# A change to a kernel

A Trainium2 kernel in raw Bass. Each change is traced through the code before it is run; then its result is given, and at the end why.

## The inputs

From the reference program:

~~~python
D_MODEL = 1024
BATCH = 1
SEQ = 256
DEPTH = 2
HEAD_DIM = 64
N_MIXERS = 2
DSW_GROUPS = ((128, 1), (512, 4), (2048, 16))
DSW_N_GROUPS = len(DSW_GROUPS)
DSW_HEADS_PER_GROUP = D_MODEL // (2 * HEAD_DIM)
DSW_HEADS = DSW_N_GROUPS * DSW_HEADS_PER_GROUP
DSW_OUT_WIDTH = DSW_HEADS_PER_GROUP * HEAD_DIM
MOBA_HEADS = D_MODEL // HEAD_DIM
MOBA_BLOCK = 256
MOBA_TOPK = 3
MOBA_Q_CHUNK = 32
D_FF = 4 * D_MODEL
REL_BUCKETS = 32
REL_MAX_DISTANCE = 2048
BIAS_HEADS = max(DSW_HEADS, MOBA_HEADS)
N_A_LAYERS = (DEPTH + 1) // 2
N_B_LAYERS = DEPTH // 2
EPS = 1e-6
NEG = -1e30
SCALE = HEAD_DIM ** -0.5
N_META = 16
N_Q_HEADS = 8
N_KV_HEADS = 2
GROUP = N_Q_HEADS // N_KV_HEADS
ATTN_WIDTH = N_Q_HEADS * HEAD_DIM
KV_WIDTH = N_KV_HEADS * HEAD_DIM
WINDOW = 128
BLOCK = 128
CONV_CH = D_MODEL // 2
CONV_WIDTH = 31
N_BUCKETS = 32
MAX_DISTANCE = 128
D_FF_2 = 2816
N_EXPERTS = 8
TOP_K = 2
D_EXPERT = 1408
N_DENSE = (DEPTH + 1) // 2
N_MOE = DEPTH // 2
ALPHA = (2 * DEPTH) ** 0.25
def setup_inputs(seed=0):
    out = dict(first_inputs(seed))
    for name, value in second_inputs(seed + 1).items():
        if name != "x":
            out[name + "_2"] = value
    return out
def setup_inputs(seed=0):
    import zlib
    import numpy as np
    out = dict(_drawn_inputs(seed))
    spreads = {}
    factors = {'norm_mix': 3.956,
     'a_q_gain': 8.0,
     'a_k_gain': 8.0,
     'b_q_gain': 8.0,
     'b_k_gain': 8.0,
     'conv_b_2': 4.421,
     'conv_ln_g_2': 6.049,
     'conv_ln_b_2': 8.0,
     'sinks_2': 8.0,
     'rel_bias_2': 2.677}
    for name, (base, spread) in spreads.items():
        noise = np.random.default_rng([zlib.crc32(name.encode()), seed]).standard_normal(out[name].shape)
        drawn = base * np.exp(spread * noise) if base else spread * noise
        out[name] = __import__('jax').numpy.asarray(drawn.astype(out[name].dtype))
    for name, factor in factors.items():
        out[name] = (out[name] * factor).astype(out[name].dtype)
    return out
~~~

## The kernel

This version passes the check below. Parts that the changes do not touch are left out, as marked.

~~~python
import math
from contextlib import ExitStack
import numpy as np
import concourse.bass as bass
from concourse import mybir
F32 = mybir.dt.float32
F32R = mybir.dt.float32r
I32 = mybir.dt.int32
ALU = mybir.AluOpType
ACT = mybir.ActivationFunctionType
AX = mybir.AxisListType.X
P = 128
D = 1024
KD = D // P
S = 256
M = 16
T = S + M
NEG = -1e30
EPS = 1e-6
LN_EPS = 1e-5
ALPHA = 4 ** 0.25
SCALE = 64 ** -0.5
UT = 16
# ... lines 24 to 27 left out
OFF = {}
_o = 0
for _n, _w in SMALL:
    OFF[_n] = _o
    _o += _w
NSMALL = _o
CONSTS = [("ident", 128), ("ones", 128), ("iota", 8), ("flip", 128)]
COFF = {}
# ... lines 36 to 40 left out
JB = 384
# ... lines 42 to 64 left out
class Tok:
    def __init__(self):
        self.sem, self.value, self.used, self.dma = None, None, False, False
class Queue:
    def __init__(self, sem):
        self.sem, self.ops = sem, []
    def __call__(self, after, method, *args, **kw):
        waits = []
        flatten(after, waits)
        for t in waits:
            t.used = True
        tok = Tok()
        self.ops.append((method, args, kw, waits, tok))
        return tok
    def count(self):
        n = 0
        for *_, tok in self.ops:
            if tok.used and not tok.dma:
                n += 1
                tok.sem, tok.value = self.sem, n
    def emit(self, eng):
        seen = {}
        for method, args, kw, waits, tok in self.ops:
            best = {}
            for t in waits:
                k = id(t.sem)
                if seen.get(k, 0) < t.value and best.get(k, (0, None))[0] < t.value:
                    best[k] = (t.value, t.sem)
            for k, (v, s) in best.items():
                eng.wait_ge(s, v)
# ... lines 95 to 98 left out
            if tok.dma:
                ins.then_inc(tok.sem, 16)
            elif tok.used:
                ins.then_inc(self.sem, 1)
# ... lines 103 to 110 left out
def model_kernel(nc, w_d, x_d, meta_d, small_d, const_d, look_d, tab1_d, tab2_d, out_d, upto=99):
    bias_d = nc.dram_tensor("bias_scratch", (56, JB), F32, kind="Internal").ap()
    ctx = ExitStack()
    with ctx:
        def sb(name, shape, dt=F32, st=ctx):
            return st.enter_context(nc.sbuf_tensor(name, shape, dt))
        def sem(name):
            return ctx.enter_context(nc.semaphore(name))
        NS, NW = 4, 3
        stg = [sb(f"stg{i}", [P, UT * P]) for i in range(NS)]
        WH = [sb(f"wh{i}", [P, UT * P], F32R) for i in range(NW)]
        WL = [sb(f"wl{i}", [P, UT * P], F32R) for i in range(NW)]
        RES = sb("res", [P, KD, T])
        XH = sb("xh", [P, KD, T], F32R)
        XL = sb("xl", [P, KD, T], F32R)
        XC = sb("xc", [P, KD, T])
        SQ = sb("sq", [P, KD, T])
        SM = sb("small", [P, NSMALL])
        CS = sb("consts", [P, NCONST])
        st6 = sb("st6", [P, 6, 64])
        DG = sb("dg", [P, 3, P])
        BC = sb("bc", [P, T])
        T1 = sb("tab1", [33, 24])
        T2 = sb("tab2", [33, 8])
        ident = CS[:, COFF["ident"]:COFF["ident"] + P]
# ... lines 136 to 138 left out
        banks = [ctx.enter_context(nc.psum_tensor(f"bank{i}", [P, 512], F32)) for i in range(8)]
        free = [None] * 8
        turn = [0]
        s_pe, s_act, s_dve, s_pool, s_sp = (sem(n) for n in ("s_pe", "s_act", "s_dve", "s_pool", "s_sp"))
        s_w = [sem(f"s_w{i}") for i in range(NS)]
        PE, AC, V, G, SP = Queue(s_pe), Queue(s_act), Queue(s_dve), Queue(s_pool), Queue(s_sp)
# ... lines 145 to 156 stand in the diff
            return i
        load_tok, split_tok, done_tok = [], [], []
        def load_unit():
            u = len(load_tok)
# ... lines 161 to 167 stand in the diff
                return
            while len(load_tok) <= u:
                load_unit()
            h, l, s = WH[u % NW], WL[u % NW], stg[u % NS]
            a = AC([load_tok[u], done_tok[u - NW] if u >= NW else None], nc.scalar.activation, h[:, :], s[:, :], ACT.Copy)
            b = V([a], nc.vector.tensor_tensor, l[:, :], s[:, :], h[:, :].bitcast(F32), ALU.subtract)
# ... lines 174 to 176 left out
        def tile_of(n):
            i = at[0]
            u, k = divmod(i, UT)
            if k == 0:
                while len(split_tok) < min(u + NW, N_UNITS):
                    split_unit()
            at[0] += n
            sl = slice(k * P, (k + n) * P)
            return WH[u % NW][:, sl], WL[u % NW][:, sl], split_tok[u]
        def tile_done(tok):
            if at[0] % UT == 0:
# ... lines 188 to 194 stand in the diff
                for kt in range(KT):
                    wh, wl, wt = tile_of(1)
                    first, last = kt == 0, kt == KT - 1
                    mm(out, wh, xh(kt), first, False, wt, free[b], xt(kt))
                    mm(out, wh, xl(kt), False, False)
# ... lines 200 to 224 stand in the diff
            return t
        tiles1 = [(16, 128), (144, 128)]
        tiles2 = [(16, 128), (144, 128), (0, 16)]
        def token_sums(src, kts, tiles, dst, after, scale, eps):
            b = bank()
            for i, (c, n) in enumerate(tiles):
                for kt in range(kts):
                    tok = mm(banks[b][0:n, i:i + 1], src[:, kt, c:c + n], ones[:, 0:1], kt == 0, kt == kts - 1,
                             after[kt], free[b])
            outs = []
            for n, lo, hi in ((128, 0, 2), (16, 2, 3)):
                if len(tiles) == 2 and lo == 2:
                    continue
                outs.append(V([tok], nc.vector.tensor_scalar, dst[0:n, lo:hi], banks[b][0:n, lo:hi], scale, eps, ALU.mult, ALU.add))
            free[b] = outs
            return outs
        def along_columns(col, tiles, dst, after, wait_dst):
# ... lines 242 to 247 left out
            free[b] = AC([tok, wait_dst], nc.scalar.activation, dst[:, lo:T], banks[b][:, lo:T], ACT.Copy)
            return free[b]
        dg_read = []
        def rms_input(gname, layer, after, xwait):
            xt, sq = [], []
            for kt in range(KD):
                g = small(gname, layer * 8 + kt)
                r = RES[:, kt, M:T]
                h = AC([after[kt], xwait], nc.scalar.activation, XH[:, kt, M:T], r, ACT.Copy, scale=g)
                l = V([h], nc.vector.scalar_tensor_tensor, XL[:, kt, M:T], r, g, XH[:, kt, M:T].bitcast(F32), ALU.mult, ALU.subtract)
# ... lines 258 to 289 stand in the diff
            lread, ptread, zread = [None, None], [None, None], [None, None]
            keep = {}
            outs = []
            def front(i, j):
                k = i % 2
                nq, nk = j["nq"], j["nk"]
                groups, col = [], 512
# ... lines 297 to 322 left out
                    xs.append(x)
                y = xs
                if j["sink"] is not None:
                    y = [xs, AC([t], nc.scalar.activation, z[0:nq, k, 6:7], j["sink"], ACT.Exp, bias=nm, scale=-1.0)]
                if not one:
# ... lines 328 to 339 stand in the diff
                    wide = ch[n0][1]
                    n1 = n0
                    while n1 < len(ch) and n1 < n0 + 4 and ch[n1][1] == wide:
# ... lines 343 to 373 stand in the diff
                b = bank()
                for i, (c, w) in enumerate(tiles):
                    tok = PE([after, free[b]], nc.tensor.transpose, banks[b][:, c:c + w], O[0:w, i, nt * P:(nt + 1) * P], ident[0:w, 0:w])
                lo = min(c for c, _ in tiles)
                h = AC([tok, xwait], nc.scalar.activation, XH[:, kt0 + nt, lo:T], banks[b][:, lo:T], ACT.Copy)
                l = V([h], nc.vector.tensor_tensor, XL[:, kt0 + nt, lo:T], banks[b][:, lo:T], XH[:, kt0 + nt, lo:T].bitcast(F32), ALU.subtract)
                free[b] = [l]
                xt.append([h, l])
            return xt
        xh_f = lambda kt: XH[:, kt, M:T]
        xl_f = lambda kt: XL[:, kt, M:T]
        xh_t = lambda kt, tt: XH[:, kt, M + tt * P:M + (tt + 1) * P]
        xl_t = lambda kt, tt: XL[:, kt, M + tt * P:M + (tt + 1) * P]
        def last(q):
            return q.ops[-1][-1]
        def everyone():
            return [last(q) for q in (PE, AC, V, G) if q.ops]
        res_after = [res_t] * KD
        def mixer(layer, NGR, HG, row0):
            nonlocal res_after
            st = ExitStack()
# ... lines 395 to 506 stand in the diff
            nonlocal res_after
            st = ExitStack()
            HH = sb(f"HH{layer}", [P, 32, S], F32R, st)
            HL = sb(f"HL{layer}", [P, 32, S], F32R, st)
            NR = 3
            tmp = [sb(f"ft{layer}{i}", [P, S], F32, st) for i in range(NR)]
            tm2 = [sb(f"fu{layer}{i}", [P, S], F32, st) for i in range(NR)]
            pend = everyone()
            xt, sq = rms_input("nffn", layer, res_after, pend)
# ... lines 516 to 540 left out
        phase_end = None
# ... lines 542 to 549 left out
        def layer_norm(X, kts, gname, bname, li, eps, after, wait, post):
# ... lines 551 to 553 left out
            mu = AC([tok, wait], nc.scalar.activation, BC[:, :], banks[b][:, 0:T], ACT.Copy, scale=1.0 / (kts * P))
            free[b] = mu
            sq, xc = [], []
            for kt in range(kts):
                c = V([mu, wait, after[kt]], nc.vector.tensor_tensor, XC[:, kt, :], X[:, kt, 0:T], BC[:, :], ALU.subtract)
                xc.append(c)
                sq.append(AC([c, wait], nc.scalar.activation, SQ[:, kt, :], XC[:, kt, :], ACT.Square))
# ... lines 561 to 564 left out
            out = []
            for kt in range(kts):
                y = V([bc, pe_sq], nc.vector.scalar_tensor_tensor, SQ[:, kt, :], XC[:, kt, :], small(gname, li * kts + kt), BC[:, :], ALU.mult, ALU.mult)
                out.append(post(kt, SQ[:, kt, :], small(bname, li * kts + kt), y))
            return out
# ... lines 570 to 578 stand in the diff
        xt = None
        if upto >= 5:
            pend = everyone()
            xt = layer_norm(RES, KD, "embg", "embb", 0, LN_EPS, res_after, pend, split_norm(RES, pend))
        xh_a = lambda kt: XH[:, kt, :]
        xl_a = lambda kt: XL[:, kt, :]
        def mix_layer(li, xt):
            st = ExitStack()
            pend = everyone()
            BW = sb(f"BW{li}", [P, 8, S], F32, st)
# ... lines 589 to 593 left out
            QT = sb(f"Q2{li}", [P, 4, T], F32, st)
            KT = sb(f"K2{li}", [P, T], F32, st)
            VF = sb(f"VF{li}", [P, T], F32, st)
            V2 = sb(f"V2{li}", [P, 3, P], F32, st)
            HC = sb(f"HC{li}", [P, 4, 30 + T], F32, st)
            AC4 = sb(f"CA{li}", [P, 4, T], F32, st)
            SG = sb(f"SG{li}", [P, 2, KD, T], F32, st)
            MH = sb(f"MH{li}", [P, KD, T], F32R, st)
            ML = sb(f"ML{li}", [P, KD, T], F32R, st)
            O = sb(f"O2{li}", [P, 3, 512], F32, st)
# ... lines 604 to 669 stand in the diff
                h = AC([r, xdone], nc.scalar.activation, XH[:, 4 + kt, :], XC[:, kt, :], ACT.Copy)
                l = V([h], nc.vector.tensor_tensor, XL[:, 4 + kt, :], XC[:, kt, :], XH[:, 4 + kt, :].bitcast(F32), ALU.subtract)
                return [h, l]
# ... lines 673 to 686 stand in the diff
            new = []
            def evac_o(nt, ps, tok):
                t = V([tok, xt[nt]], nc.vector.scalar_tensor_tensor, RES[:, nt, :], RES[:, nt, :], ALPHA, ps, ALU.mult, ALU.add)
                new.append(t)
                return t
            gemm(KD, KD, lambda kt: MH[:, kt, :], lambda kt: ML[:, kt, :], lambda kt: mt[kt], T, evac_o)
            st.close()
            pend = everyone()
# ... lines 695 to 697 left out
            def evac(i, ps, tok):
                nt, up = divmod(i, 2)
                k = nt % len(tmp)
                if not up:
                    t = AC([tok, rd[k], pend], nc.scalar.activation, tmp[k][:, 0:n], ps, ACT.Silu)
                    rd[k] = [t]
                    return t
                t = V([tok, rd[k]], nc.vector.tensor_tensor, tm2[k][:, 0:n], tmp[k][:, 0:n], ps, ALU.mult)
                h = AC([t, pend], nc.scalar.activation, HH[:, nt, 0:n], tm2[k][:, 0:n], ACT.Copy)
                l = V([h], nc.vector.tensor_tensor, HL[:, nt, 0:n], tm2[k][:, 0:n], HH[:, nt, 0:n].bitcast(F32), ALU.subtract)
                ht.append([h, l])
                rd[k] = [h, l]
                return t
# ... lines 711 to 719 left out
            def evac(nt, ps, tok):
                t = V([tok, xt[nt]], nc.vector.scalar_tensor_tensor, RES[:, nt, :], RES[:, nt, :], ALPHA, ps, ALU.mult, ALU.add)
                new.append(t)
                return t
# ... lines 724 to 727 left out
        def moe(xt):
# ... lines 729 to 733 left out
            CB = sb("CB", [P, 2, S], F32, st)
# ... lines 735 to 782 left out
                def evac(nt, ps, tok):
                    t = V([tok, cb, acc[nt], xt], nc.vector.tensor_tensor, XC[:, nt, M:T], ps, CB[:, k, :], ALU.mult)
                    acc[nt] = G([t, acc[nt]], nc.gpsimd.tensor_tensor, RES[:, nt, M:T], RES[:, nt, M:T], XC[:, nt, M:T], ALU.add)
                    cr.append(t)
                    return t
# ... lines 788 to 818 left out
        def _(eng):
            AC.emit(eng)
        @block.vector
        def _(eng):
            V.emit(eng)
        @block.tensor
        def _(eng):
            PE.emit(eng)
# ... lines 827 to 849 stand in the diff
        else:
            for e in range(8):
                parts += [paired_tiles(i["moe_w_gate_2"][0, e], i["moe_w_up_2"][0, e]), feature_tiles(i["moe_w_down_2"][0, e])]
    w = np.concatenate(parts)
    return np.ascontiguousarray(w.reshape(-1, UT, P, P).transpose(0, 2, 1, 3)).reshape(-1, P, UT * P)
# ... lines 855 to 864 left out
    return np.ascontiguousarray(np.concatenate(c, axis=1))
def layout(i):
    ident = np.eye(P, dtype=np.float32)
# ... lines 868 to 872 left out
            "small": small_params(i), "consts": consts, "look": lookups(),
# ... lines 874 to 885 left out
~~~

## The check

Each version is built for the chip and then run in the instruction-level simulator with its race detector on. The run must end, and the outputs must be finite and agree with the reference within bounds. A version can fail by a data race, a semaphore race, a deadlock, NaN or inf, wrong values, a read of memory that it has not written, or a refusal by the build. The simulator fills memory that was never written with NaN and refuses most reads of bytes that still belong to an earlier tile. The race detector takes semaphore waits and drains, with what follows from them, as order. Queue order serves between TensorE's matmuls and transposes, except in the row-tile case below; on another engine it does not order a compute instruction's write after an earlier compute instruction's read, whatever the distance. It also counts as data races, when nothing orders them, two engines on one PSUM bank and 32-partition quadrant, reads included; two matmuls from different row tiles of one tiling mode into one bank and quadrant; and two Pool instructions in which different Q7 cores both read or both write the same 16 partitions, the cores being counted from each operand's start partition. A wait on an engine's compute instruction covers its earlier compute instructions. Most reads of SBUF or PSUM bytes last written under another tensor's name are refused, padding included.

## Change 1, to the kernel above

~~~diff
--- before.py
+++ after.py
@@ -145,12 +145,14 @@
         block = ctx.enter_context(nc.Block())
         def small(name, i, n=1):
             return SM[:, OFF[name] + i:OFF[name] + i + n]
-        def start(dst, src, s, value, *after):
-            tok = SP(after, nc.sync.dma_start, dst, src)
+        def start(q, eng, dst, src, s, value, *after):
+            tok = q(after, eng.dma_start, dst, src)
             tok.sem, tok.value, tok.dma = s, value, True
             return tok
         def dma(dst, src, name, *after):
-            return start(dst, src, sem(name), 16, *after)
+            return start(SP, nc.sync, dst, src, sem(name), 16, *after)
+        def side_dma(dst, src, name, *after):
+            return start(G, nc.gpsimd, dst, src, sem(name), 16, *after)
         def bank():
             i = turn[0] % 8
             turn[0] += 1
@@ -161,7 +163,7 @@
             if u >= N_UNITS:
                 return
             after = split_tok[u - NS] if u >= NS else None
-            load_tok.append(start(stg[u % NS][:, :], w_d[u], s_w[u % NS], 16 * (u // NS + 1), after))
+            load_tok.append(start(SP, nc.sync, stg[u % NS][:, :], w_d[u], s_w[u % NS], 16 * (u // NS + 1), after))
         def split_unit():
             u = len(split_tok)
             if u >= N_UNITS:
@@ -188,7 +190,7 @@
                 done_tok.append(tok)
         def mm(out, a, b, start, stop, *after):
             return PE([*after], nc.tensor.matmul, out, a, b, start=start, stop=stop)
-        def gemm(KT, NT, xh, xl, xt, n, evac):
+        def gemm(KT, NT, xh, xl, xt, n, evac, pump=None):
             for nt in range(NT):
                 b = bank()
                 out = banks[b][:, 0:n]
@@ -200,25 +202,12 @@
                     tok = mm(out, wl, xh(kt), False, last)
                     tile_done(tok)
                 free[b] = evac(nt, out, tok)
-        def gemm_tok(KT, NG, xh, xl, xt, evac):
-            for g in range(NG):
-                bs = [bank(), bank()]
-                toks = [None, None]
-                for kt in range(KT):
-                    wh, wl, wt = tile_of(4)
-                    first, last = kt == 0, kt == KT - 1
-                    for tt in range(2):
-                        out = banks[bs[tt]][:, :]
-                        mm(out, xh(kt, tt), wh, first, False, wt, free[bs[tt]], xt(kt))
-                        mm(out, xl(kt, tt), wh, False, False)
-                        toks[tt] = mm(out, xh(kt, tt), wl, False, last)
-                    tile_done(toks[1])
-                for tt in range(2):
-                    free[bs[tt]] = evac(g, tt, banks[bs[tt]][:, :], toks[tt])
+                if pump is not None:
+                    pump(nt)
         def rsqrt(a, r, tmp, after):
             t = V([after], nc.vector.tensor_scalar, tmp.bitcast(I32), a.bitcast(I32), 1, None, ALU.logical_shift_right)
             t = V([t], nc.vector.tensor_scalar, r.bitcast(I32), tmp.bitcast(I32), -1.0, MAGIC, ALU.mult, ALU.add)
-            for _ in range(4):
+            for _ in range(3):
                 t = V([t], nc.vector.tensor_tensor, tmp, r, r, ALU.mult)
                 t = V([t], nc.vector.scalar_tensor_tensor, tmp, tmp, -0.5, a, ALU.mult, ALU.mult)
                 t = V([t], nc.vector.scalar_tensor_tensor, r, tmp, 1.5, r, ALU.add, ALU.mult)
@@ -258,32 +247,36 @@
                 xt.append([h, l])
                 sq.append(G([after[kt], xwait], nc.gpsimd.tensor_tensor, SQ[:, kt, M:T], r, r, ALU.mult))
             return xt, sq
+        res_t = dma(RES[:, :, M:T], x_d, "s_x")
+        after_s = dma(SM[:, :], small_d, "s_s")
         after_c = dma(CS[:, :], const_d, "s_c")
-        after_s = dma(SM[:, :], small_d, "s_s")
         first = ExitStack()
         LOOK = sb("look", [33, 6 * JB], F32, first)
-        lt = [dma(T1[:, :], tab1_d, "s_t1"), dma(T2[:, :], tab2_d, "s_t2"), dma(LOOK[:, :], look_d, "s_lk")]
-        res_t = dma(RES[:, :, M:T], x_d, "s_x")
-        meta_t = dma(RES[:, :, 0:M], meta_d, "s_m")
         base = [after_c, after_s]
         for q in (PE, AC, V, G):
             q(base, None)
         for _ in range(NW):
             split_unit()
+        dw_all = SM[:, OFF["dw"]:OFF["dw"] + 248]
+        prep = [V(base, nc.vector.tensor_scalar, small("gains", 2 * l), small("gains", 2 * l), SCALE, None, ALU.mult) for l in range(2)]
+        prep.append(V(base, nc.vector.tensor_scalar, dw_all, dw_all, 0.5, None, ALU.mult))
+        lt = [side_dma(T1[:, :], tab1_d, "s_t1"), side_dma(T2[:, :], tab2_d, "s_t2"), side_dma(LOOK[:, :], look_d, "s_lk")]
+        meta_t = side_dma(RES[:, :, 0:M], meta_d, "s_m")
         bias_t = []
-        for i, (tab, c0, n, row) in enumerate([(T1, 0, 8, 0), (T1, 8, 8, 8), (T1, 16, 8, 16), (T1, 0, 16, 24),
-                                               (T2, 0, 8, 40), (T2, 0, 8, 48)]):
-            b = bank()
-            tok = mm(banks[b][0:n, 0:JB], tab[0:33, c0:c0 + n], LOOK[:, i * JB:(i + 1) * JB], True, True, lt)
-            buf = sb(f"bb{i}", [16, JB], F32, first)
-            free[b] = AC([tok], nc.scalar.activation, buf[0:n, :], banks[b][0:n, 0:JB], ACT.Copy)
-            bias_t.append(dma(bias_d[row:row + n, :], buf[0:n, :], f"s_bw{i}", free[b]))
+        bufs = [sb(f"bb{i}", [16, JB], F32, first) for i in range(6)]
+        def prepare_bias():
+            for i, (tab, c0, n, row) in enumerate([(T1, 0, 8, 0), (T1, 8, 8, 8), (T1, 16, 8, 16), (T1, 0, 16, 24),
+                                                   (T2, 0, 8, 40), (T2, 0, 8, 48)]):
+                b = bank()
+                tok = mm(banks[b][0:n, 0:JB], tab[0:33, c0:c0 + n], LOOK[:, i * JB:(i + 1) * JB], True, True, lt, free[b])
+                buf = bufs[i]
+                free[b] = AC([tok], nc.scalar.activation, buf[0:n, :], banks[b][0:n, 0:JB], ACT.Copy)
+                bias_t.append(side_dma(bias_d[row:row + n, :], buf[0:n, :], f"s_bw{i}", free[b]))
         first.close()
         def toeplitz(dst, row, heads, at, n, rows, name, *after):
             src = bass.AP(bias_d.tensor, row * JB + at - (rows - 1), [[1, rows], [JB, heads], [1, n]])
-            return dma(dst, src, name, after)
-        def attention(jobs, st, NKmax, tag):
-            NCH = max(len(j["chunks"]) for j in jobs)
+            return side_dma(dst, src, name, after)
+        def attention(jobs, st, NKmax, NCH, tag):
             L = [sb(f"L{tag}{i}", [P, NKmax], F32, st) for i in range(2)]
             PT = [sb(f"PT{tag}{i}", [P, NCH, P], F32, st) for i in range(2)]
             z = sb(f"z{tag}", [P, 2, 8], F32, st)
@@ -328,12 +321,10 @@
                     y = V([y], nc.vector.tensor_tensor, r, z[0:nq, k, 5:6], z[0:nq, k, 6:7], ALU.add)
                 y = V([y], nc.vector.reciprocal, ri, r)
                 keep[i] = (xs, y)
-            def back(i, j):
+            def turn_over(i, j):
                 k = i % 2
-                nq = j["nq"]
-                x, y = keep.pop(i)
-                ri = z[0:nq, k, 4:5]
-                ch = j["chunks"]
+                nq, ch = j["nq"], j["chunks"]
+                x, y = keep[i]
                 pt = []
                 n0 = 0
                 while n0 < len(ch):
@@ -343,31 +334,38 @@
                         n1 += 1
                     b = bank()
                     for c in range(n0, n1):
-                        tok = PE([x, free[b]], nc.tensor.transpose, banks[b][0:wide, (c - n0) * P:(c - n0) * P + nq], L[k][0:nq, ch[c][0]:ch[c][0] + wide], ident[0:nq, 0:nq])
+                        tok = PE([x, free[b]], nc.tensor.transpose, banks[b][0:wide, (c - n0) * P:(c - n0) * P + nq],
+                                 L[k][0:nq, ch[c][0]:ch[c][0] + wide], ident[0:nq, 0:nq])
                     n = n1 - n0
                     if nq == P:
-                        cp = (PT[k][0:wide, n0:n1, :].rearrange("p a b -> p (a b)"), banks[b][0:wide, 0:n * P])
+                        dst, src = PT[k][0:wide, n0:n1, :].rearrange("p a b -> p (a b)"), banks[b][0:wide, 0:n * P]
                     else:
-                        cp = (PT[k][0:wide, n0, 0:nq], banks[b][0:wide, 0:nq])
+                        dst, src = PT[k][0:wide, n0, 0:nq], banks[b][0:wide, 0:nq]
                         assert n == 1
-                    free[b] = AC([tok, ptread[k]], nc.scalar.activation, cp[0], cp[1], ACT.Copy)
+                    free[b] = AC([tok, ptread[k]], nc.scalar.activation, dst, src, ACT.Copy)
                     pt.append(free[b])
                     n0 = n1
                 lread[k] = tok
+                keep[i] = (pt, y)
+            def values(i, j):
+                k = i % 2
+                nq, ch = j["nq"], j["chunks"]
+                pt, y = keep.pop(i)
                 b = bank()
                 for c, (_, wide, vap) in enumerate(ch):
                     tok = mm(banks[b][0:nq, 0:64], PT[k][0:wide, c, 0:nq], vap, c == 0, c == len(ch) - 1, pt, free[b], j["vafter"])
                 ptread[k] = tok
-                t = AC([tok, y], nc.scalar.activation, j["out"], banks[b][0:nq, 0:64], ACT.Copy, scale=ri)
-                free[b] = t
-                zread[k] = t
-                outs.append(t)
-            for i in range(len(jobs) + 1):
+                free[b] = AC([tok, y], nc.scalar.activation, j["out"], banks[b][0:nq, 0:64], ACT.Copy, scale=z[0:nq, k, 4:5])
+                zread[k] = free[b]
+                outs.append(free[b])
+            def step(i):
+                if i >= 2:
+                    values(i - 2, jobs[i - 2])
+                if 1 <= i <= len(jobs):
+                    turn_over(i - 1, jobs[i - 1])
                 if i < len(jobs):
                     front(i, jobs[i])
-                if i >= 1:
-                    back(i - 1, jobs[i - 1])
-            return outs, [lread, ptread]
+            return step, outs
         def to_features(O, NT, tiles, n, after, xwait, kt0=0):
             xt = []
             for nt in range(NT):
@@ -395,112 +393,132 @@
             nh = NGR * 8
             BT = sb(f"BT{layer}", [P, nh, S], F32, st)
             bt = []
-            if layer == 0:
-                for g in range(3):
-                    bt.append(toeplitz(BT[:, g * 8:(g + 1) * 8, :], row0 + g * 8, 8, 127, S, P, f"s_bt{layer}{g}", bias_t))
-            else:
-                bt.append(toeplitz(BT[:, :, :], row0, 16, 127, S, P, f"s_bt{layer}", bias_t, phase_end))
             QT = sb(f"QT{layer}", [P, 2, NGR * 4, S], F32, st)
             VT = sb(f"VT{layer}", [P, 2, NGR, 512], F32, st)
-            NO = HG
-            O = sb(f"O{layer}", [P, 2, NO * 64], F32, st)
+            O = sb(f"O{layer}", [P, 2, HG * 64], F32, st)
+            NK, NCH = (768, 6) if layer == 0 else (256, 2)
+            jobs, ready = [], []
+            step, outs = attention(jobs, st, NK, NCH, f"m{layer}")
             xt, sq = rms_input("nmix", layer, res_after, phase_end)
             stt = st6[:, 0, 0:2]
             rst = st6[:, 1, 0:2]
             rstd = []
-            def stats():
-                t = token_sums(SQ, KD, tiles1, stt, sq, 1.0 / D, EPS)
-                rstd.append(rsqrt(stt, rst, st6[:, 2, 0:2], t))
             ssq, rr, rtmp = st6[:, 3, :], st6[:, 4, :], st6[:, 5, :]
-            raw = [XC[:, :, :].rearrange("p a b -> p (a b)")[:, i * 512:(i + 1) * 512] for i in range(4)]
-            sqr = [SQ[:, :, :].rearrange("p a b -> p (a b)")[:, i * 512:(i + 1) * 512] for i in range(4)]
-            rawread, sqread = [None] * 4, [None] * 4
-            sums = {}
-            qk_done, v_done = [], []
-            sqfree = []
-            def evac(g, tt, ps, tok):
-                kind, gr = divmod(g, NGR)
-                if not rstd:
-                    stats()
-                    sqfree.append(last(PE))
+            flat = lambda b: b[:, :, :].rearrange("p a b -> p (a b)")
+            raw = [flat(XC)[:, i * 256:(i + 1) * 256] for i in range(8)]
+            sqr = [flat(SQ)[:, i * 256:(i + 1) * 256] for i in range(8)]
+            rawread, sqread = [None] * 8, [None] * 8
+            ssread = [None, None]
+            sums, pend = [], []
+            done = [0]
+            def evac(kind, g, half, tt, ps, tok, turn):
                 if kind == 2:
-                    t = AC([tok, rstd, bt], nc.scalar.activation, VT[:, tt, gr, :], ps, ACT.Copy, scale=rst[:, tt:tt + 1])
-                    v_done.append(t)
+                    t = AC([tok, rstd, bt], nc.scalar.activation, VT[:, tt, g, half * 256:(half + 1) * 256], ps, ACT.Copy,
+                           scale=rst[:, tt:tt + 1])
+                    ready.append(t)
                     return t
-                i = (g % 2) * 2 + tt
+                i = turn * 4 + kind * 2 + tt
                 a = AC([tok, rstd, rawread[i]], nc.scalar.activation, raw[i], ps, ACT.Copy, scale=rst[:, tt:tt + 1])
-                q = G([a, sqread[i], sq, rstd], nc.gpsimd.tensor_tensor, sqr[i], raw[i], raw[i], ALU.mult)
-                so = (g % 2) * 16 + tt * 8
-                r = V([q, sums.get(g - 2)], nc.vector.reduce_sum, ssq[:, so:so + 8], sqr[i].rearrange("p (h d) -> p h d", h=8), AX)
+                q = G([a, sqread[i], rstd], nc.gpsimd.tensor_tensor, sqr[i], raw[i], raw[i], ALU.mult)
+                so = turn * 16 + kind * 8 + tt * 4
+                r = V([q, ssread[turn]], nc.vector.reduce_sum, ssq[:, so:so + 4], sqr[i].rearrange("p (h d) -> p h d", h=4), AX)
                 sqread[i] = r
-                sums.setdefault(g, []).append(r)
-                if tt == 1:
-                    o = (g % 2) * 16
-                    t = V([sums[g]], nc.vector.tensor_scalar, ssq[:, o:o + 16], ssq[:, o:o + 16], 1.0 / 64, EPS, ALU.mult, ALU.add)
-                    t = rsqrt(ssq[:, o:o + 16], rr[:, o:o + 16], rtmp[:, o:o + 16], t)
-                    for t2 in range(2):
-                        j = (g % 2) * 2 + t2
-                        rb = rr[:, o + t2 * 8:o + t2 * 8 + 8].unsqueeze(2).to_broadcast([P, 8, 64])
-                        n = V([t], nc.vector.tensor_tensor, raw[j].rearrange("p (h d) -> p h d", h=8), raw[j].rearrange("p (h d) -> p h d", h=8), rb, ALU.mult)
-                        sums[g].append(n)
-                        pend.append((kind, gr, t2, j, n))
+                sums.append(r)
                 return a
-            pend = []
-            gain = small("gains", 2 * layer, 2)
+            def head_norms(g, half, turn):
+                o = turn * 16
+                t = V([sums], nc.vector.tensor_scalar, ssq[:, o:o + 16], ssq[:, o:o + 16], 1.0 / 64, EPS, ALU.mult, ALU.add)
+                t = rsqrt(ssq[:, o:o + 16], rr[:, o:o + 16], rtmp[:, o:o + 16], t)
+                sums.clear()
+                ns = []
+                for kind in range(2):
+                    for tt in range(2):
+                        i = turn * 4 + kind * 2 + tt
+                        v = raw[i].rearrange("p (h d) -> p h d", h=4)
+                        rb = rr[:, o + kind * 8 + tt * 4:o + kind * 8 + tt * 4 + 4].unsqueeze(2).to_broadcast([P, 4, 64])
+                        n = V([t], nc.vector.tensor_tensor, v, v, rb, ALU.mult)
+                        ns.append(n)
+                        pend.append((kind, g, half, tt, i, n))
+                ssread[turn] = ns
             def transposes():
                 while pend:
-                    kind, gr, t2, j, n = pend.pop(0)
+                    kind, g, half, tt, i, n = pend.pop(0)
                     b = bank()
-                    for c in range(4):
-                        tok = PE([n, free[b]], nc.tensor.transpose, banks[b][:, c * P:(c + 1) * P], raw[j][:, c * P:(c + 1) * P], ident)
-                    rawread[j] = tok
-                    gsc = gain[:, kind:kind + 1]
-                    free[b] = V([tok, bt], nc.vector.tensor_scalar, QT[:, kind, gr * 4:gr * 4 + 4, t2 * P:(t2 + 1) * P], banks[b][:, :].rearrange("p (c n) -> p c n", c=4), gsc, SCALE if kind == 0 else 1.0, ALU.mult, ALU.mult)
-                    qk_done.append(free[b])
-            def evac_all(g, tt, ps, tok):
-                r = evac(g, tt, ps, tok)
-                return r
-            for g in range(3 * NGR):
-                bs = [bank(), bank()]
-                toks = [None, None]
-                for kt in range(KD):
-                    wh, wl, wt = tile_of(4)
-                    first, lastk = kt == 0, kt == KD - 1
+                    for c in range(2):
+                        tok = PE([n, free[b]], nc.tensor.transpose, banks[b][:, c * P:(c + 1) * P], raw[i][:, c * P:(c + 1) * P], ident)
+                    rawread[i] = tok
+                    p0 = g * 4 + half * 2
+                    free[b] = AC([tok, bt, prep], nc.scalar.activation, QT[:, kind, p0:p0 + 2, tt * P:(tt + 1) * P],
+                                 banks[b][:, 0:256].rearrange("p (c n) -> p c n", c=2), ACT.Copy,
+                                 scale=small("gains", 2 * layer + kind))
+                    ready.append(free[b])
+            def make_jobs(hq):
+                after = [list(ready), bt]
+                for hh in range(4 * hq, 4 * hq + 4):
+                    lst = [(g, hh) for g in range(3)] if layer == 0 else [(hh // 8, hh % 8)]
                     for tt in range(2):
-                        out = banks[bs[tt]][:, :]
-                        mm(out, xh_t(kt, tt), wh, first, False, wt, free[bs[tt]], xt[kt])
-                        mm(out, xl_t(kt, tt), wh, False, False)
-                        toks[tt] = mm(out, xh_t(kt, tt), wl, False, lastk)
-                    tile_done(toks[1])
-                transposes()
-                for tt in range(2):
-                    free[bs[tt]] = evac_all(g, tt, banks[bs[tt]][:, :], toks[tt])
-            transposes()
-            jobs = []
-            for hh in range(HG):
-                for tt in range(2):
-                    nk = P * (tt + 1)
-                    segs, chunks = [], []
-                    if layer == 0:
-                        lst = [(g, hh) for g in range(3)]
-                    else:
-                        lst = [(hh // 8, hh % 8)]
-                    for si, (g, h) in enumerate(lst):
-                        po, pr = 64 * (h % 2), g * 4 + h // 2
-                        segs.append((QT[po:po + 64, 0, pr, tt * P:(tt + 1) * P], QT[po:po + 64, 1, pr, 0:nk],
-                                     BT[:, g * 8 + h, S - nk:S], si * nk))
-                        for c in range(tt + 1):
-                            chunks.append((si * nk + c * P, P, VT[:, c, g, h * 64:(h + 1) * 64]))
-                    jobs.append(dict(nq=P, nk=nk * len(lst), segs=segs, chunks=chunks, sink=None,
-                                     out=O[:, tt, hh * 64:(hh + 1) * 64], after=[qk_done, bt], vafter=v_done))
-            outs, _ = attention(jobs, st, S * len(lst), f"m{layer}")
-            ot = to_features(O, NO // 2, tiles1, S, outs, None)
+                        nk = P * (tt + 1)
+                        segs, chunks = [], []
+                        for si, (g, h) in enumerate(lst):
+                            po, pr = 64 * (h % 2), g * 4 + h // 2
+                            segs.append((QT[po:po + 64, 0, pr, tt * P:(tt + 1) * P], QT[po:po + 64, 1, pr, 0:nk],
+                                         BT[:, g * 8 + h, S - nk:S], si * nk))
+                            for c in range(tt + 1):
+                                chunks.append((si * nk + c * P, P, VT[:, c, g, h * 64:(h + 1) * 64]))
+                        jobs.append(dict(nq=P, nk=nk * len(lst), segs=segs, chunks=chunks, sink=None,
+                                         out=O[:, tt, hh * 64:(hh + 1) * 64], after=after, vafter=after))
+            def advance(n):
+                for _ in range(n):
+                    if done[0] < len(jobs):
+                        step(done[0])
+                        done[0] += 1
+            if layer == 0:
+                groups = [(half, g, half) for half in range(2) for g in range(3)]
+            else:
+                groups = [(hq, hq // 2, hq % 2) for hq in range(4)]
+            rate = 1 if layer == 0 else 3
+            for gi, (hq, g, half) in enumerate(groups):
+                for kind in range(3):
+                    bs = [bank(), bank()]
+                    toks = [None, None]
+                    for kt in range(KD):
+                        wh, wl, wt = tile_of(2)
+                        start_, lastk = kt == 0, kt == KD - 1
+                        for tt in range(2):
+                            out = banks[bs[tt]][:, 0:256]
+                            mm(out, xh_t(kt, tt), wh, start_, False, wt, free[bs[tt]], xt[kt])
+                            mm(out, xl_t(kt, tt), wh, False, False)
+                            toks[tt] = mm(out, xh_t(kt, tt), wl, False, lastk)
+                        tile_done(toks[1])
+                    if gi == 0 and kind == 0:
+                        t = token_sums(SQ, KD, tiles1, stt, sq, 1.0 / D, EPS)
+                        rstd.append(rsqrt(stt, rst, st6[:, 2, 0:2], t))
+                    transposes()
+                    for tt in range(2):
+                        free[bs[tt]] = evac(kind, g, half, tt, banks[bs[tt]][:, 0:256], toks[tt], gi % 2)
+                    if gi == 0 and kind == 0:
+                        if layer == 0:
+                            prepare_bias()
+                            for g3 in range(3):
+                                bt.append(toeplitz(BT[:, g3 * 8:(g3 + 1) * 8, :], row0 + g3 * 8, 8, 127, S, P, f"s_bt{layer}{g3}", bias_t))
+                        else:
+                            bt.append(toeplitz(BT[:, :, :], row0, 16, 127, S, P, f"s_bt{layer}", bias_t, phase_end))
+                    if kind == 1:
+                        head_norms(g, half, gi % 2)
+                    advance(rate)
+                if layer == 1 or g == 2:
+                    make_jobs(hq)
+            last_jobs = len(jobs)
+            while done[0] < last_jobs + 2:
+                step(done[0])
+                done[0] += 1
+            ot = to_features(O, HG // 2, tiles1, S, outs, None)
             new = []
             def evac_o(nt, ps, tok):
                 t = V([tok], nc.vector.tensor_tensor, RES[:, nt, M:T], RES[:, nt, M:T], ps, ALU.add)
                 new.append(t)
                 return t
-            gemm(NO // 2, KD, xh_f, xl_f, lambda kt: ot[kt], S, evac_o)
+            gemm(HG // 2, KD, xh_f, xl_f, lambda kt: ot[kt], S, evac_o)
             res_after = new
             st.close()
         def ffn1(layer):
@@ -570,9 +588,9 @@
         st_init = V([everyone()], nc.vector.memset, st6[:, 0:2, 0:8], 1.0)
         def split_norm(X, wait):
             def post(kt, y, bias, tok):
-                r = AC([tok], nc.scalar.activation, X[:, kt, :], y, ACT.Identity, bias=bias)
-                h = AC([r, wait], nc.scalar.activation, XH[:, kt, :], X[:, kt, :], ACT.Copy)
-                l = V([h], nc.vector.tensor_tensor, XL[:, kt, :], X[:, kt, :], XH[:, kt, :].bitcast(F32), ALU.subtract)
+                h = AC([tok, wait], nc.scalar.activation, XH[:, kt, :], y, ACT.Identity, bias=bias)
+                l = V([h], nc.vector.scalar_tensor_tensor, XL[:, kt, :], y, bias, XH[:, kt, :].bitcast(F32), ALU.add, ALU.subtract)
+                r = G([tok], nc.gpsimd.tensor_scalar, X[:, kt, :], y, bias, None, ALU.add)
                 return [r, h, l]
             return post
         res_after = [[t, meta_t] for t in res_after]
@@ -604,66 +622,102 @@
             nsink = sb(f"ns{li}", [P, 8], F32, st)
             nst = V([pend], nc.vector.tensor_scalar, nsink[:, :], small("sinks", li * 8, 8), -1.0, None, ALU.mult)
             zt = G([pend], nc.gpsimd.memset, HC[:, :, 0:30], 0.0)
-            qk, vt, hc, sgt = [], [], [], {}
-            sgate = [None]
+            qk, vt, sgt = [], [], {}
+            tg = [None] * 4
             def evac(nt, ps, tok):
-                if nt < 4:
-                    t = AC([tok, pend], nc.scalar.activation, QT[:, nt, :], ps, ACT.Copy, scale=SCALE)
+                if nt < 8:
+                    c = nt // 2
+                    if nt % 2 == 0:
+                        tg[c] = AC([tok, pend], nc.scalar.activation, HC[:, c, 30:30 + T], ps, ACT.Tanh, scale=0.5)
+                        return tg[c]
+                    hc[c] = V([tok, tg[c], zt], nc.vector.scalar_tensor_tensor, HC[:, c, 30:30 + T], HC[:, c, 30:30 + T], 1.0, ps,
+                              ALU.add, ALU.mult)
+                    return hc[c]
+                if nt < 12:
+                    t = AC([tok, pend], nc.scalar.activation, QT[:, nt - 8, :], ps, ACT.Copy, scale=SCALE)
                     qk.append(t)
-                elif nt == 4:
+                elif nt == 12:
                     t = AC([tok, pend], nc.scalar.activation, KT[:, :], ps, ACT.Copy)
                     qk.append(t)
-                elif nt == 5:
+                elif nt == 13:
                     t = AC([tok, pend], nc.scalar.activation, VF[:, :], ps, ACT.Copy)
                     vt.append(t)
-                elif nt < 14:
-                    c = (nt - 6) // 2
-                    if nt % 2 == 0:
-                        t = AC([tok, pend], nc.scalar.activation, HC[:, c, 30:30 + T], ps, ACT.Sigmoid)
-                        sgate[0] = t
-                    else:
-                        t = V([tok, sgate[0], zt], nc.vector.tensor_tensor, HC[:, c, 30:30 + T], HC[:, c, 30:30 + T], ps, ALU.mult)
-                        hc.append(t)
                 else:
                     w, c = divmod(nt - 14, 8)
-                    t = AC([tok, pend], nc.scalar.activation, SG[:, w, c, :], ps, ACT.Sigmoid)
+                    t = AC([tok, pend], nc.scalar.activation, SG[:, w, c, :], ps, ACT.Tanh, scale=0.5)
                     sgt[(w, c)] = t
                 return t
-            gemm(KD, 30, xh_a, xl_a, lambda kt: xt[kt], T, evac)
-            xdone = last(PE)
-            b = bank()
-            for i, (c, w) in enumerate(tiles2):
-                tok = PE([vt, free[b]], nc.tensor.transpose, banks[b][0:w, i * P:(i + 1) * P], VF[:, c:c + w], ident)
-            v1 = AC([tok, pend], nc.scalar.activation, V2[:, 0:2, :].rearrange("p a b -> p (a b)"), banks[b][:, 0:2 * P], ACT.Copy)
-            v2 = AC([tok, pend], nc.scalar.activation, V2[0:M, 2, :], banks[b][0:M, 2 * P:3 * P], ACT.Copy)
-            free[b] = [v1, v2]
-            acc = [None] * 4
-            for k in range(31):
-                for c in range(4):
-                    w = small("dw", (li * 4 + c) * 31 + k)
-                    src = HC[:, c, k:k + T]
+            acc, taps = [None] * 4, [0] * 4
+            NPR = 4
+            PR = SQ[:, :, :].rearrange("p (c i) t -> p c i t", c=2)
+            prr = [[None] * NPR, [None] * NPR]
+            def tap(c):
+                k = taps[c]
+                if k == 31:
+                    return
+                taps[c] += 1
+                w = small("dw", (li * 4 + c) * 31 + k)
+                src = HC[:, c, k:k + T]
+                cb = small("cb", li * 4 + c)
+                if c < VC:
                     if k == 0:
-                        cb = small("cb", li * 4 + c)
-                        acc[c] = V([hc, zt, pend], nc.vector.tensor_scalar, AC4[:, c, :], src, w, cb, ALU.mult, ALU.add)
+                        acc[c] = V([hc[c], pend, prep], nc.vector.tensor_scalar, AC4[:, c, :], src, w, cb, ALU.mult, ALU.add)
                     else:
                         acc[c] = V([acc[c]], nc.vector.scalar_tensor_tensor, AC4[:, c, :], src, w, AC4[:, c, :], ALU.mult, ALU.add)
+                elif k == 0:
+                    acc[c] = AC([hc[c], pend, prep], nc.scalar.activation, AC4[:, c, :], src, ACT.Identity, scale=w, bias=cb)
+                else:
+                    i = k % NPR
+                    a = AC([hc[c], pend, prr[c - VC][i]], nc.scalar.activation, PR[:, c - VC, i, :], src, ACT.Copy, scale=w)
+                    acc[c] = G([a, acc[c]], nc.gpsimd.tensor_tensor, AC4[:, c, :], AC4[:, c, :], PR[:, c - VC, i, :], ALU.add)
+                    prr[c - VC][i] = acc[c]
+            VC = 3
+            hc = [None] * 4
             jobs = []
-            for h in range(8):
-                po, pr = 64 * (h // 4), h % 4
-                vh = slice(64 * (h // 4), 64 * (h // 4) + 64)
-                for tt, (c0, nq) in ((2, tiles2[2]), (0, tiles2[0]), (1, tiles2[1])):
-                    q = QT[po:po + 64, pr, c0:c0 + nq]
-                    segs = [(q, KT[po:po + 64, 0:M], BM[0:nq, tt, h, :], 0)]
-                    chunks = [(0, M, V2[0:M, 2, vh])]
-                    nk = M
-                    if tt < 2:
-                        w = P * (tt + 1)
-                        segs.append((q, KT[po:po + 64, M:M + w], BW[:, h, S - w:S], M))
-                        chunks += [(M + c * P, P, V2[:, c, vh]) for c in range(tt + 1)]
-                        nk += w
-                    jobs.append(dict(nq=nq, nk=nk, segs=segs, chunks=chunks, sink=nsink[0:nq, h:h + 1],
-                                     out=O[0:nq, tt, h * 64:(h + 1) * 64], after=[qk, bt, nst], vafter=[v1, v2]))
-            outs, _ = attention(jobs, st, T, f"b{li}")
+            step, outs = attention(jobs, st, T, 3, f"b{li}")
+            done = [0]
+            def make_jobs():
+                b = bank()
+                for i, (c, w) in enumerate(tiles2):
+                    tok = PE([vt, free[b]], nc.tensor.transpose, banks[b][0:w, i * P:(i + 1) * P], VF[:, c:c + w], ident)
+                v1 = AC([tok, pend], nc.scalar.activation, V2[:, 0:2, :].rearrange("p a b -> p (a b)"), banks[b][:, 0:2 * P], ACT.Copy)
+                v2 = AC([tok, pend], nc.scalar.activation, V2[0:M, 2, :], banks[b][0:M, 2 * P:3 * P], ACT.Copy)
+                free[b] = [v1, v2]
+                for h in range(8):
+                    po, pr = 64 * (h // 4), h % 4
+                    vh = slice(64 * (h // 4), 64 * (h // 4) + 64)
+                    for tt, (c0, nq) in ((2, tiles2[2]), (0, tiles2[0]), (1, tiles2[1])):
+                        q = QT[po:po + 64, pr, c0:c0 + nq]
+                        segs = [(q, KT[po:po + 64, 0:M], BM[0:nq, tt, h, :], 0)]
+                        chunks = [(0, M, V2[0:M, 2, vh])]
+                        nk = M
+                        if tt < 2:
+                            w = P * (tt + 1)
+                            segs.append((q, KT[po:po + 64, M:M + w], BW[:, h, S - w:S], M))
+                            chunks += [(M + c * P, P, V2[:, c, vh]) for c in range(tt + 1)]
+                            nk += w
+                        jobs.append(dict(nq=nq, nk=nk, segs=segs, chunks=chunks, sink=nsink[0:nq, h:h + 1],
+                                         out=O[0:nq, tt, h * 64:(h + 1) * 64], after=[qk, bt, nst], vafter=[v1, v2]))
+            def pump(nt):
+                for c in range(4):
+                    if hc[c] is not None:
+                        for _ in range(2):
+                            tap(c)
+                if nt == 14:
+                    make_jobs()
+                if nt >= 14:
+                    for _ in range(2):
+                        if done[0] < len(jobs) + 2:
+                            step(done[0])
+                            done[0] += 1
+            gemm(KD, 30, xh_a, xl_a, lambda kt: xt[kt], T, evac, pump)
+            xdone = last(PE)
+            while min(taps) < 31:
+                for c in range(4):
+                    tap(c)
+            while done[0] < len(jobs) + 2:
+                step(done[0])
+                done[0] += 1
             ot = to_features(O, 4, tiles2, T, outs, xdone)
             def post(kt, y, bias, tok):
                 r = AC([tok], nc.scalar.activation, XC[:, kt, :], y, ACT.Silu, bias=bias)
@@ -673,14 +727,16 @@
             ct = layer_norm(AC4, 4, "clg", "clb", li, LN_EPS, acc, None, post)
             mt = []
             def evac_a(nt, ps, tok):
-                sgt[(0, nt)] = V([tok, sgt[(0, nt)]], nc.vector.tensor_tensor, SG[:, 0, nt, :], SG[:, 0, nt, :], ps, ALU.mult)
+                sgt[(0, nt)] = V([tok, sgt[(0, nt)]], nc.vector.scalar_tensor_tensor, SG[:, 0, nt, :], SG[:, 0, nt, :], 1.0, ps,
+                                 ALU.add, ALU.mult)
                 return sgt[(0, nt)]
             gemm(4, KD, xh_a, xl_a, lambda kt: ot[kt], T, evac_a)
             def evac_c(nt, ps, tok):
-                t = V([tok, sgt[(1, nt)]], nc.vector.tensor_tensor, SG[:, 1, nt, :], SG[:, 1, nt, :], ps, ALU.mult)
+                t = V([tok, sgt[(1, nt)]], nc.vector.scalar_tensor_tensor, SG[:, 1, nt, :], SG[:, 1, nt, :], 1.0, ps, ALU.add, ALU.mult)
                 m = V([t, sgt[(0, nt)]], nc.vector.tensor_tensor, SG[:, 0, nt, :], SG[:, 0, nt, :], SG[:, 1, nt, :], ALU.add)
-                h = AC([m, pend], nc.scalar.activation, MH[:, nt, :], SG[:, 0, nt, :], ACT.Copy)
-                l = V([h], nc.vector.tensor_tensor, ML[:, nt, :], SG[:, 0, nt, :], MH[:, nt, :].bitcast(F32), ALU.subtract)
+                h = AC([m, pend], nc.scalar.activation, MH[:, nt, :], SG[:, 0, nt, :], ACT.Copy, scale=0.5)
+                l = V([h], nc.vector.scalar_tensor_tensor, ML[:, nt, :], SG[:, 0, nt, :], 0.5, MH[:, nt, :].bitcast(F32),
+                      ALU.mult, ALU.subtract)
                 mt.append([h, l])
                 return t
             gemm(4, KD, lambda kt: XH[:, 4 + kt, :], lambda kt: XL[:, 4 + kt, :], lambda kt: ct[kt], T, evac_c)
@@ -827,23 +883,25 @@
 def feature_tiles(w):
     k, n = w.shape
     return w.reshape(k // P, P, n // P, P).transpose(2, 0, 1, 3).reshape(-1, P, P)
-def token_tiles(w):
+def head_tiles(w, groups, order):
     k, n = w.shape
-    return w.reshape(k // P, P, n // 512, 4, P).transpose(2, 0, 3, 1, 4).reshape(-1, P, P)
+    t = w.reshape(k // P, P, 3, groups, 2, 2, P)
+    return np.concatenate([t[:, :, kind, g, half].transpose(0, 2, 1, 3).reshape(-1, P, P)
+                           for g, half in order for kind in range(3)])
 def paired_tiles(a, b):
     k, n = a.shape
     return np.stack([feature_tiles(a).reshape(n // P, k // P, P, P), feature_tiles(b).reshape(n // P, k // P, P, P)],
                     axis=1).reshape(-1, P, P)
 def weight_stream(i):
-    parts = [token_tiles(i["a_w_qkv"][0]), feature_tiles(i["a_w_o"][0]),
+    parts = [head_tiles(i["a_w_qkv"][0], 3, [(g, h) for h in range(2) for g in range(3)]), feature_tiles(i["a_w_o"][0]),
              feature_tiles(i["ffn_w1"][0]), feature_tiles(i["ffn_w2"][0]),
-             token_tiles(i["b_w_qkv"][0]), feature_tiles(i["b_w_o"][0]),
+             head_tiles(i["b_w_qkv"][0], 2, [(g, h) for g in range(2) for h in range(2)]), feature_tiles(i["b_w_o"][0]),
              feature_tiles(i["ffn_w1"][1]), feature_tiles(i["ffn_w2"][1])]
     heads = np.arange(512).reshape(2, 4, 64).transpose(1, 0, 2).reshape(-1)
     for l in range(2):
         w = i["w_in_2"][l]
-        parts += [feature_tiles(w[:, heads]), feature_tiles(w[:, 512:768]),
-                  paired_tiles(w[:, 1280:1792], w[:, 768:1280]), feature_tiles(w[:, 1792:])]
+        parts += [paired_tiles(w[:, 1280:1792], w[:, 768:1280]), feature_tiles(w[:, heads]), feature_tiles(w[:, 512:768]),
+                  feature_tiles(w[:, 1792:])]
         parts += [feature_tiles(i["w_attn_proj_2"][l]), feature_tiles(i["w_conv_proj_2"][l]), feature_tiles(i["w_out_2"][l])]
         if l == 0:
             parts += [paired_tiles(i["ffn_w_gate_2"][0], i["ffn_w_up_2"][0]), feature_tiles(i["ffn_w_down_2"][0])]
~~~

### Trace

1. Hunks in order.
- `start` takes a queue and an engine; `side_dma` issues from G, each with its own semaphore.
- `gemm` gains `pump`; `gemm_tok` goes; `rsqrt` has 3 rounds.
- Setup: DMA order changes, `prep` scales SM columns in place, and six `bb` buffers exist up front. `prepare_bias` runs later, after `first.close()`.
- Attention splits into `front`, `turn_over`, `values` and `step`.
- Mixer: 256-wide groups, eight `raw`/`sqr` slots in XC/SQ, jobs added as groups finish.
- `split_norm`: RES is written by Pool.
- `mix_layer`: tanh gates, taps in `pump`, channel 3 through AC and G with products in SQ, jobs from `nt == 14`.
- Output gates use tanh; the host weight order follows.

2. Can moving DMAs to G close a cycle of waits? A `Tok` exists only after its op is appended, and every wait names an existing token, so every edge points backward in program order. For kind 0 of the first group, G holds the table and meta DMAs, the rms squares, two `q` squares, the bias stores and the toeplitz loads. The squares need `rstd`, whose `token_sums` is queued before `evac`. Bias stores need AC, which needs PE, which needs `lt`, earlier on G. No cycle. `count()` skips DMA tokens, and each side DMA has a private semaphore to 16, so no shared count arises.

3. `everyone()` takes `last(G)`. Could that be a DMA token, which would not cover earlier Pool compute? After each mixer the last G op is a `q` square from later groups; after `ffn1` it is a square too; inside `mix_layer` the memset `zt` and the taps follow; after a `split_norm` it is the new `tensor_scalar`. In the printed calls the token is a compute one.

4. Memory of `first`. LOOK is 6*384*4 = 9216 bytes and six `bb` are 6*1536 = 9216, in all 18432 per partition. After the close, BT0 is allocated first: 24*256*4 = 24576 bytes, so it spans all of them; QT0, VT0, L and PT lie past them. Can BT0 be written before LOOK and `bb` are read? Its only writers are the toeplitz DMAs with `bias_t` as `after`, and `prepare_bias()` runs just before, so all six store tokens are present. Each store follows an AC evacuation that follows the matmul reading LOOK. The bytes are read under their own names before BT0 is written. Building the access patterns after the close changes no address, and instructions are emitted at the end anyway.

5. SM in place: `prep` waits `base`. Gains are read by the QT evacuation, which waits `prep`. Taps at k=0 wait `prep`, on V and on AC for channel 3; later taps follow on queues that already waited. The dw width 248 = 2*4*31 fits the index `(li*4+c)*31+k`.

6. Mixer buffers. `i = turn*4 + kind*2 + tt` runs 0..7; 8*256 = 2048 columns fit in 8*272 = 2176. Group 0 writes raw 0..3, group 1 raw 4..7, group 2 returns to 0..3 with `rawread[i]`, the PE transpose; that waits norm `n`, which waits the sums and so the Pool square. `sqr[i]` waits `sqread[i]`. Was dropping `sq` from `q` unsafe? `rstd` follows `token_sums`, whose matmuls wait every `sq[kt]` and read SQ, so both orders are kept.
The small statistics: `reduce_sum` waits `ssread[turn]`, the four norms that last read `rr`. The new sums feed `t`, so the rewrites of ssq, rtmp and rr are ordered on V by waits, not by queue position.

7. Banks: at kind 2, two outputs are held, then four transposes take four more, six of eight. At group 0 kind 0, two plus `token_sums` is three. No bank is handed out again before its `free` is set. `prepare_bias` runs after both `free[bs[tt]]` are set and passes `free[b]`.

8. Does the QT/VT write of layer 1 fall on live ffn bytes? Both evacuations wait `bt`, whose DMA waits `phase_end`. In layer 0 `bt` is empty only for the kind 0 evacuation, which writes raw, not QT. Pending norms are first transposed at kind 2, after the toeplitz tokens exist.

9. Growing job list. Layer 0 first makes jobs after g=2: 8 jobs for heads 0..3, whose QT pairs and VT halves all stand in `ready`. `make_jobs(hq)` comes after the kind 2 evacuation and the transposes. Layer 1 makes 8 jobs per group and `hh//8`, `hh%8` match `hq//2`, `hq%2`. `advance` stops at `len(jobs)`, resumes at the same index, and the tail runs to len+2: step(len) turns over len-1, step(len+1) takes values of len-1.

10. Two slots with three stages. At step 5: `values(3)` slot 1, `turn_over(4)` slot 0, `front(5)` slot 1. L[1] was read by `turn_over(3)` in step 4, so `lread[1]` is set; z[1] is read by `values(3)`, queued just before `front(5)`. PT[0] is rewritten after `ptread[0]` from `values(2)` in step 4. The interior waits of `front` are left out; the tokens it used before are still set before it.

11. Weight order. `head_tiles` yields, per (g, half) and kind, kt then two 128-column tiles, which is `tile_of(2)`; 16 is divisible by 2. Layer 0 order is half outer, g inner on both sides; layer 1 is g outer. In `mix_layer`, the paired gate/value tiles are nt 0..7, q 8..11, k 12, v 13, gates 14..29, as in `evac`.

12. Values. sigmoid(x) is 0.5*(1+tanh(x/2)): HC holds twice the gated value and dw carries 0.5, with the bias unscaled. The output gates sum doubled terms and MH/ML use 0.5. SCALE moved to gains column 2*l only, kind 0. Three Newton rounds from about 3.4% give about 2e-3, 5e-6, then rounding level.

13. Channel 3: PR slot k%4 is in SQ. AC waits `prr`, the Pool add that read the slot, and Pool waits `a` and `acc`. Is SQ free at first? `pend` covers the AC, V and Pool readers of the previous norm. The later norm of AC4 writes SQ with `wait` None, but its squares wait `c`, then `mu`, then the sums over all four `acc`, including the last Pool add. HC's zero prefix reaches taps through `zt` inside `hc[c]`. Closed.

14. Pool write of RES: `r` waits `tok` on V, which follows `bc` and `pe_sq`; a wait on V covers its earlier reads of X, and PE's reads lie behind `mu`. Consumers wait `xt[nt]`, containing `r`. Both operands are SBUF, as the Trainium skill's GPSIMD page demands for Pool, and no PSUM is touched. The new vector forms have one PSUM input each at most, as the PSUM page requires.

15. `make_jobs` at nt 14 has `vt` and all five `qk`. After `gemm`, `xdone = last(PE)` covers all XH reads. Remaining taps and steps are drained before `to_features` and the norm.

16. No fault found. The riskiest access is the delayed read of LOOK and `bb` inside BT0's bytes, closed by `toeplitz(..., bias_t)`. Next is PR in SQ, closed by `prr` and `pend`. The rest of the doubt lies in omitted lines. The forecast is a pass.

Verdict before the run: it passes the check (chance of passing: 80 in 100).

### Result

The version passed the check.

## Why change 1 passed

A near version was refused by the build:

~~~text
AssertionError: ran out of SBUF while allocating tensor PTb00 (dt.float32[128, 3, 128]); need 1536B, have 800B (base=228544, top=229344)
  line 855, in model_kernel: xt = mix_layer(0, xt)
  line 676, in mix_layer: step, outs = attention(jobs, st, T, 3, f"b{li}")
  line 281, in attention: PT = [sb(f"PT{tag}{i}", [P, NCH, P], F32, st) for i in range(2)]
  line 116, in sb: return st.enter_context(nc.sbuf_tensor(name, shape, dt))
~~~

From that version to this one:

~~~diff
--- before.py
+++ after.py
@@ -269,5 +269,5 @@
                                                    (T2, 0, 8, 40), (T2, 0, 8, 48)]):
                 b = bank()
-                tok = mm(banks[b][0:n, 0:JB], tab[0:33, c0:c0 + n], LOOK[:, i * JB:(i + 1) * JB], True, True, lt)
+                tok = mm(banks[b][0:n, 0:JB], tab[0:33, c0:c0 + n], LOOK[:, i * JB:(i + 1) * JB], True, True, lt, free[b])
                 buf = bufs[i]
                 free[b] = AC([tok], nc.scalar.activation, buf[0:n, :], banks[b][0:n, 0:JB], ACT.Copy)
@@ -494,4 +494,8 @@
                         t = token_sums(SQ, KD, tiles1, stt, sq, 1.0 / D, EPS)
                         rstd.append(rsqrt(stt, rst, st6[:, 2, 0:2], t))
+                    transposes()
+                    for tt in range(2):
+                        free[bs[tt]] = evac(kind, g, half, tt, banks[bs[tt]][:, 0:256], toks[tt], gi % 2)
+                    if gi == 0 and kind == 0:
                         if layer == 0:
                             prepare_bias()
@@ -500,7 +504,4 @@
                         else:
                             bt.append(toeplitz(BT[:, :, :], row0, 16, 127, S, P, f"s_bt{layer}", bias_t, phase_end))
-                    transposes()
-                    for tt in range(2):
-                        free[bs[tt]] = evac(kind, g, half, tt, banks[bs[tt]][:, 0:256], toks[tt], gi % 2)
                     if kind == 1:
                         head_norms(g, half, gi % 2)
@@ -649,5 +650,5 @@
             acc, taps = [None] * 4, [0] * 4
             NPR = 4
-            PR = sb(f"PR{li}", [P, 2, NPR, T], F32, st)
+            PR = SQ[:, :, :].rearrange("p (c i) t -> p c i t", c=2)
             prr = [[None] * NPR, [None] * NPR]
             def tap(c):
~~~

In the near version the tightest place is space in `mix_layer`. The near version allocated `PR` on its own: 2\*4\*272\*4 = 8704 bytes per partition. The message says `PTb00` needs 1536 bytes and has 800. That fixes the cause: this version uses `PR = SQ[:, :, :].rearrange("p (c i) t -> p c i t", c=2)`, the same 8 by 272 floats. At that point 800 + 8704 = 9504 bytes are free, and the two `PT` buffers plus `z` take 3072 + 64, leaving 6368. The rule is the build's capacity, from the message.

Sharing `SQ` stays safe because the first products wait `pend`, each slot's rewrite waits `prr[c - VC][i]`, the Pool add that read it, and the later norm's writes follow `mu`, which depends on every `acc`.

The near version differed elsewhere too, not run past the build. It called `prepare_bias()` before `free[bs[tt]]` was set, and its bias matmul lacked `free[b]`. Two output banks, one for `token_sums` and six for the bias make nine turns over eight banks, so the sixth bias matmul would take the first output bank, likely before its evacuation. Here the evacuations are queued first and `free[b]` is passed.

On a chip. No chip run of this version is shown, and a pass in the simulator leaves that open.

The trace in hindsight. The decision rested on steps 7 and 13: step 7 closes the bank reuse, step 13 the ordering of `PR` inside `SQ`. The gap is space: no step formed a total for `mix_layer` or noticed that `PR` costs nothing only because it lives in `SQ`, though a separate 8704-byte buffer would not have fitted. The total could not be formed fully from the print, since one allocation and the widths in `SMALL` are left out. Step 10 leaned on the unseen waits of `front`, and step 13 on the unseen sums inside `layer_norm`. The pass settles those two for the simulator only, and settles that the build finds room.

To carry over. When a change adds a scratch buffer beside phase buffers, check both that it fits and, if it is laid over an idle buffer, that waits cover the old readers, each slot's reuse and the next owner. When work is moved between a matmul and its evacuation, count bank turns while those outputs are held.
